# A change to a kernel

A Trainium2 kernel in raw Bass. Each change is traced through the code before it is run; then its result is given, and at the end why.

## The inputs

From the reference program:

~~~python
D_MODEL = 1024
BATCH = 1
SEQ = 128
DEPTH = 2
DEC_BATCH = 1
DEC_SEQ = 512
PAST_LEN = 128
GRID_W = 64
N_EVEN = (DEPTH + 1) // 2
N_ODD = DEPTH // 2
D_MIX = D_MODEL
D_A = D_MIX // 2
H_A = 4
DH_A = D_A // H_A
CHUNK = 128
D_RG = D_MIX // 2
H_RG = 8
BLK_RG = D_RG // H_RG
CONV_W = 4
RG_C = 8.0
HEAD_DIM = 64
N_HEADS = D_MIX // HEAD_DIM
N_KV = 4
GQA = N_HEADS // N_KV
WINDOW = 128
QBLK = 128
ROPE_BASE = 10000.0
D_FF = 4 * D_MODEL
N_MOD = 6
EPS = 1e-6
NEG_INF = -1e30
kernel_name = 'hybrid_dit_gmlp_rglru_swa_step'
~~~

The reference program's inputs, by name, type and shape:

~~~text
x_prompt: float32 [1, 128, 1024]
x_sample: float32 [1, 512, 1024]
c: float32 [1, 1024]
state_rglru: float32 [1, 1, 2, 512]
cache_k: float32 [1, 1, 128, 4, 64]
cache_v: float32 [1, 1, 128, 4, 64]
c_ctx: float32 [1024]
w_mod: float32 [2, 1024, 6144]
b_mod: float32 [2, 6144]
norm_mix_pre: float32 [2, 1024]
norm_mix_post: float32 [2, 1024]
norm_ffn_pre: float32 [2, 1024]
norm_ffn_post: float32 [2, 1024]
w_ffn_in: float32 [2, 1024, 4096]
w_ffn_out: float32 [2, 4096, 1024]
w_in_even: float32 [1, 1024, 2048]
w_out_even: float32 [1, 1024, 1024]
gmlp_norm: float32 [1, 512]
gmlp_ws: float32 [1, 4, 128, 128]
gmlp_bs: float32 [1, 4, 128]
rg_conv_w: float32 [1, 2, 4, 512]
rg_conv_b: float32 [1, 2, 512]
rg_wa: float32 [1, 2, 8, 64, 64]
rg_ba: float32 [1, 2, 512]
rg_wi: float32 [1, 2, 8, 64, 64]
rg_bi: float32 [1, 2, 512]
rg_lambda: float32 [1, 2, 512]
w_qkv: float32 [1, 1024, 1536]
w_out_odd: float32 [1, 1024, 1024]
attn_sink: float32 [1, 16]
~~~

## The kernel

This version passes the check below. Parts that the changes do not touch are left out, as marked.

~~~python
from contextlib import ExitStack
import numpy as np
import concourse.bass as bass
from concourse import mybir
P = 128
D = 1024
KD = D // P
TT = 5
TOK = TT * P
LAT = 4
FF = 4 * D
FC = FF // 512
HD = 64
NKV = 4
N_MOD = 6
RAWN = 2
RING = 6
# ... lines 18 to 21 left out
AWAY.update({(layer, c, half, kh): ("ff_first", "ff_second")[kh] for layer, c in ((0, 5), (1, 0), (1, 1), (1, 3), (1, 5))
             for half in (0, 1) for kh in (0, 1)})
# ... lines 24 to 30 stand in the diff
    n = dict(block=0, a=0, b=0, m=0)
    def load(kind, **spec):
# ... lines 33 to 35 left out
        loads.append(dict(kind=kind, first=n["block"], blocks=blocks, m=n["m"], **spec))
        n["block"] += blocks
        return len(loads) - 1
    def step(kind, uses_a=0, uses_b=0, uses_m=0, frees=0, **spec):
        s = dict(kind=kind, a=n["a"], b=n["b"], m=n["m"], split=[], **spec)
        n["a"] += uses_a
        n["b"] += uses_b
        n["m"] += uses_m
        if frees:
            done = n.setdefault("freed", 0)
            s["split"] = list(range(done + RING, done + RING + frees))
            n["freed"] = done + frees
        s["frees"] = frees
        steps.append(s)
        return s
    pend = []
    def flush():
        if pend:
            kind, layer, c, half, k = pend.pop()
            step(kind, uses_m=1, layer=layer, c=c, half=half, n=k)
    cb, nread, nvec = [0], [0], [0]
    def mod_load(layer, c, half):
        ld = load("mod", layer=layer, c=c, half=half, kh=0, n=nread[0], vec=None)
        load("mod", layer=layer, c=c, half=half, kh=1, n=nread[0], vec=None)
        return ld
    def mod(layer, c, half, ld=None):
        flush()
        if ld is None:
            ld = mod_load(layer, c, half)
        step("mod", uses_m=1, layer=layer, c=c, half=half, ld=ld, n=cb[0])
        pend.append(("modfin", layer, c, half, cb[0]))
        cb[0] += 1
        nread[0] += 1
    def apair(what, tile, src, col, ld=None, kh=0):
        if ld is None:
            ld = load("acols", src=src, col=col)
        step("A", uses_a=2, frees=2, what=what, tile=tile, j=loads[ld]["first"], kh=kh)
    def bgroup(what, nb, t, j, ph=None):
# ... lines 74 to 81 left out
    def P_(ph, t, parts=("post", "pre")):
        for part in parts:
# ... lines 84 to 87 left out
    def T_(ph, t, cut=True, groups=False):
        step("T", uses_m=0 if groups else 2, uses_b=2 if groups else 0, ph=ph, t=t, tm=n["m"], tb=n["b"] if groups else None, n=tcount[0])
        if cut:
            cut_()
    def cut_():
        of = next(s for s in reversed(steps) if s["kind"] == "T")
        step("cut", ph=of["ph"], t=of["t"], tm=of["tm"], tb=of["tb"], n=tcount[0])
        tcount[0] += 1 - of["ph"] % 2
    def normed(ph, t):
        behind = 3 if ph == 2 else 2
        early = ph == 2 and t == TT - 1
# ... lines 99 to 106 left out
    def gate_out(layer, c, half):
        step("gout", q=gate_no(layer, c, half))
# ... lines 109 to 111 left out
    def ffn(layer, fillers, ahead=None):
        fill = list(fillers)
        ph = 1 if layer == 0 else 3
        first_unit, done = 2 * n["block"], len(funits)
        n["block"] += FFN_BLOCKS
        last_out = [i for i, s in enumerate(steps) if s["kind"] == "B" and s["what"] == "wout" and s["ph"] == ph]
        w1_ld, w2_ld = {}, {}
        def w1_load(p):
            w1_ld[p] = load("w1s", layer=layer, p=p)
        def w2_load(p):
            w2_ld[p] = load("w2s", layer=layer, p=p)
        events = []
        def product(p, name):
            step("P", layer=layer, p=p, name=name, count=nproduct[0])
            nproduct[0] += 1
            events.append(len(steps) - 1)
# ... lines 128 to 173 stand in the diff
        for name in ("P1", "P6", "P2", "P5", "P7", "P4", "P3"):
            product(PAIRS - 1, name)
        for t in range(TT):
# ... lines 177 to 182 left out
            if ph + 1 < 4:
                normed(ph + 1, t)
# ... lines 185 to 240 stand in the diff
            s = steps[i]
            if s["kind"] == "P":
                s["unit"] = by_name[layer, s["p"], OPERANDS[s["name"]][0]]
# ... lines 244 to 249 stand in the diff
                s["units"] = [[by_name[layer, p, kt, nh] for p in (PAIRS - 2, PAIRS - 1) for kt in (0, 1)] for nh in (0, 1)]
# ... lines 251 to 257 left out
    ld = load("acols", src=("w_in",), col=1536)
# ... lines 259 to 280 left out
    fill = [(0, 2, 0), (0, 2, 1), (0, 3, 0), (0, 3, 1)]
    after = {("v", 0): [(rg, 0, 0)], ("v", 1): [(rg, 0, 1), (mod, *fill[0])], ("v", 2): [(root, 0)], ("v", 4): [(rg, 1, 0)],
             ("u", 0): [(rg, 1, 1), (step, "vroot"), (mod, *fill[1])], ("u", 1): [(root, 1)], ("u", 2): [(rg, 2, 0), (mod, *fill[2])],
             ("u", 3): [(rg, 2, 1)], ("u", 4): [(root, 2)]}
# ... lines 285 to 294 left out
    ld = load("acols", src=("w_in",), col=1024)
# ... lines 296 to 334 left out
    units = [(g, t) for t in range(TT) for g in range(NKV)]
    last = len(units) - 1
    def unit(kind, i, **uses):
        step(kind, n=i, g=units[i][0], t=units[i][1], **uses)
# ... lines 339 to 356 left out
        asked = n["m"] - 1
# ... lines 358 to 369 left out
    def keys_turned(t, group=None):
# ... lines 371 to 445 left out
    groups = [i for i, s in enumerate(steps) if s["kind"] == "B"]
    behind = {i: k for i, k in zip(groups, groups[1:]) if steps[i]["what"] == steps[k]["what"]}
    at = 0
# ... lines 449 to 459 left out
        place = last_inputs if i == first_gates else behind.get(i, i) if rank > 1 else i
# ... lines 461 to 468 left out
        at = max([at, place] + [mod_step[ld] for ld in ring[max(0, ring.index(owner[j]) - 9):max(0, ring.index(owner[j]) - (0 if loads[owner[j] - 1].get("away") else 1))] if ld in mod_step])
# ... lines 470 to 473 left out
OPERANDS = {"P1": ("A11", "B11"), "P2": ("A12", "B21"), "P3": ("S4", "B22"), "P4": ("A22", "T4"), "P5": ("S1", "T1"),
            "P6": ("S2", "T2"), "P7": ("S3", "T3")}
OUTPUT = {"P2": (0, 0), "P7": (1, 1), "P4": (1, 0), "P3": (0, 1)}
# ... lines 477 to 488 left out
def hybrid_step(nc, A):
    f32, f32r, bf16 = mybir.dt.float32, mybir.dt.float32r, mybir.dt.bfloat16
    ALU, ACT, AX = mybir.AluOpType, mybir.ActivationFunctionType, mybir.AxisListType
    LOADS, STEPS, FUNITS = schedule()
    ctx = ExitStack()
    with ctx:
# ... lines 495 to 499 left out
        def sem(name):
            return ctx.enter_context(nc.semaphore(name))
# ... lines 502 to 505 left out
        HH = sb("HH", [P, KD, TOK], f32r)
        HL = sb("HL", [P, KD, TOK], f32r)
        WHF = alias("WHF", [P, RING * 1024])
        WHU = alias("WHU", [P, UNITS, 512], f32r)
        WH = sb("WH", [P, RING, 1024], f32r)
        WLU = alias("WLU", [P, UNITS, 512], f32r)
        WL = sb("WL", [P, RING, 1024], f32r)
        RAW = sb("RAW", [P, RAWN, 2048])
        MX = alias("MX", [P, 2 * AS * TOK])
        MXR = alias("MXR", [P, 2 * AS * TOK], f32r)
# ... lines 516 to 521 left out
        HFR = alias("HFR", [P, 4 * HALF], f32r)
        HFF = alias("HFF", [P, 4 * HALF])
# ... lines 524 to 541 left out
        NS = sb("NS", [P, 8])
# ... lines 543 to 547 left out
        PS = ctx.enter_context(nc.psum_tensor("PS", [P, 8, 512], f32))
# ... lines 549 to 569 left out
        XCR = alias("XCR", [P, 2 * TOK], f32r)
# ... lines 571 to 574 left out
        FH = MXR[:, 0:4 * TOK].rearrange("p (s n) -> p s n", s=4)
        FL = MXR[:, 4 * TOK:8 * TOK].rearrange("p (s n) -> p s n", s=4)
        FZ = MX[:, 4 * TOK:8 * TOK].rearrange("p (s n) -> p s n", s=4)
        def quarter(v):
            return v.rearrange("p (k n) -> p k n", k=4)
        LATE = slice(HALF, TOK)
        HLF = EARLY_H[:, KD * TOK:2 * KD * TOK].rearrange("p (k n) -> p k n", k=KD)
        SHI = {"T1": HH[:, 0:4, LATE], "T2": quarter(XT[:, 0:4 * HALF]), "T3": quarter(XCR[:, :]), "T4": quarter(XT[:, 8 * HALF:12 * HALF])}
        SLO = {"T1": HL[:, 0:4, LATE], "T2": quarter(XT[:, 4 * HALF:8 * HALF]), "T3": quarter(HFR[:, :]), "T4": quarter(XT[:, 12 * HALF:16 * HALF])}
        SRAW = {"T1": HLF[:, 0:4, LATE], "T2": quarter(XTF[:, 4 * HALF:8 * HALF]), "T3": quarter(HFF[:, :]),
              "T4": quarter(XTF[:, 12 * HALF:16 * HALF])}
        MOVING = {"B11": (HH[:, 0:4, 0:HALF], HL[:, 0:4, 0:HALF]), "B21": (HH[:, 4:8, 0:HALF], HL[:, 4:8, 0:HALF]),
                  "B22": (HH[:, 4:8, LATE], HL[:, 4:8, LATE]), **{name: (SHI[name], SLO[name]) for name in SHI}}
        PAIR_COLS = (slice(0, 64), slice(64, 192), slice(192, HALF))
        PAIR_TILES = ((0, 2), (0, 1, 3), (1, 2, 4))
        ACCF = ACC.rearrange("p t n -> p (t n)")
        def raw_rows(t, kts):
            return ACC[:, t, P * kts[0]:P * kts[1]].rearrange("p (k n) -> p k n", n=P)
        def early_rows(c, kts):
            if c == 0:
                return raw_rows(0, kts)[:, :, 0:64]
            at = D * (c - 1) + P * kts[0] + 64
            both = ACCF[:, at:at + 2 * (D - 64)].rearrange("p (a m) -> p a m", a=2)[:, :, 0:512]
            return both.rearrange("p a (k n) -> p k a n", n=P)[:, :, :, 0:64]
        def late_rows(c, kts):
            return raw_rows(2, kts)[:, :, 64:P] if c == 0 else raw_rows(c + 2, kts)
        def in_pieces(v, c):
            return v if c == 0 else v.rearrange("p k (a n) -> p k a n", a=2)
        def token_cols(v, t):
            return v[:, :, P * t:P * t + P]
# ... lines 605 to 631 left out
        FF_LOADS = [[i for i, ld in enumerate(LOADS) if ld.get("away") == place] for place in ("ff_first", "ff_second")]
# ... lines 633 to 638 left out
        h0_mod, h0_hi, h0_lo = sem("h0_mod"), sem("h0_hi"), sem("h0_lo")
# ... lines 640 to 647 stand in the diff
        ff_hi, ff_lo = sem("ff_hi"), sem("ff_lo")
        a_ready = [sem(f"a_ready{i}") for i in range(2)]
        a_free = [sem(f"a_free{i}") for i in range(2)]
        b_ready = [sem(f"b_ready{i}") for i in range(2)]
# ... lines 652 to 679 left out
        PT_TILES, done = [], [0, 0]
# ... lines 681 to 688 left out
        def upto(eng, pair, n):
            eng.wait_ge(pair[n % 2], n // 2 + 1)
# ... lines 691 to 704 left out
        for s in STEPS:
# ... lines 706 to 713 stand in the diff
        LAST_OUT = [[s["b"] for s in STEPS if s["kind"] == "B" and s["what"] == "wout" and s["ph"] == ph][-1] for ph in (1, 3)]
# ... lines 715 to 744 left out
        def step_done(eng, s):
# ... lines 746 to 749 left out
            elif s["kind"] == "G2":
# ... lines 751 to 756 stand in the diff
            if j == 0:
# ... lines 758 to 763 left out
            for sh in (1, 2, 3):
                for lo, hi in ((0, P), (P, TOK)):
                    dst, src = (slice(lo + sh, hi), slice(lo, hi - sh)) if d == 0 else (slice(lo, hi - sh), slice(lo + sh, hi))
# ... lines 767 to 776 left out
        def pt_copies(eng, copy, i, who, kts):
            for q, (unit, kt, by, _) in enumerate(PT_TILES):
                if unit == i and by == who and kt in kts:
# ... lines 780 to 785 left out
                    copy(weights_t(i, kt), pt_bank(i, kt)).then_inc(pt_ready[who], 1)
        def w_view(ld, b):
            place = raw(ld)
# ... lines 789 to 792 left out
        def ring_view(buf, ld, j):
            k = LOADS[ld]["kind"]
# ... lines 795 to 800 stand in the diff
                BLOCK_LOAD[ld["first"] + b] = (i, b)
        def raw_arrived(eng, ld):
            if LOADS[ld].get("away") in ("ff_first", "ff_second"):
                which = int(LOADS[ld]["away"] == "ff_second")
                eng.wait_ge(ff_in[which], 16 * (FF_LOADS[which].index(ld) + 1))
            elif ld in EARLY:
                eng.wait_ge(early_in[ld], 16)
# ... lines 808 to 835 left out
        def turned(s, q):
            if s["tb"] is None:
                return m_bank(s["tm"] + q), s["tm"] + q, m_ready, m_free
            return PS[:, 4 + (s["tb"] + q) % 2, :], s["tb"] + q, b_ready, b_free
# ... lines 840 to 855 stand in the diff
        GATES = [nc.dram_tensor(f"gates{q}", (2, 512), f32).ap() for q in range(8)]
        block = ctx.enter_context(nc.Block())
        @block.sync
        def _(sp):
# ... lines 860 to 862 left out
            for i, ld in enumerate(LOADS):
                if i in EARLY:
                    place = ld.get("away")
# ... lines 866 to 923 left out
        def _(act):
            own = [0]
            def link(ins):
                own[0] += 1
                ins.then_inc(act_done, 1)
                act.wait_ge(act_done, own[0])
# ... lines 930 to 957 left out
            def turned_rows(s):
                ph, t = s["ph"], s["t"]
                v, layer = min(t, 1), ph // 2
                bank, u, ready, free = turned(s, 1)
                act.wait_ge(mod_done, 2 * ph + 2)
                upto(act, ready, u)
                for i in range(4):
                    f = 4 + i
# ... lines 966 to 988 stand in the diff
                    link(nc.scalar.activation(z, z, ACT.Relu))
                link(nc.scalar.activation(z, z, ACT.Square))
                nc.scalar.copy(FH[:, 2 * (p % 2) + f, out_cols(late)], z).then_inc(ff_hi, 1)
            for s in STEPS:
# ... lines 993 to 1050 left out
                elif k == "xt":
                    act.wait_ge(xt_mm, s["t"] + 1)
                    nc.scalar.copy(ACC[:, s["t"], 512:1024], xt_banks(s["t"])[1]).then_inc(xt_hi, 1)
                elif k == "h0":
                    f = s["f"]
                    act.wait_ge(h0_mod, f + 1)
                    nc.scalar.copy(HH[:, f, :].rearrange("p (t n) -> p t n", t=TT), first_h(f)).then_inc(h0_hi, 1)
                elif k == "cut" and s["ph"] % 2:
# ... lines 1059 to 1074 stand in the diff
                    ph, t, n_ = s["ph"], s["t"], s["n"]
                    v = min(s["t"], 1)
                    bank, u, ready, free = turned(s, 1)
# ... lines 1078 to 1201 left out
        def _(pool):
# ... lines 1203 to 1211 left out
            for s in STEPS:
# ... lines 1213 to 1238 left out
                if k == "cut" and s["ph"] % 2:
                    t, layer = s["t"], s["ph"] // 2
                    pool.wait_ge(f_hi[1], TT * layer + t + 1)
                    src = raw_rows(t, (4, 8))
                    nc.gpsimd.tensor_tensor(token_cols(HL[:, 4:8, :], t), src, token_cols(HH[:, 4:8, :], t).bitcast(f32), ALU.subtract)\
# ... lines 1244 to 1256 stand in the diff
                    cols = slice(t * P, t * P + P)
                    nc.gpsimd.tensor_tensor(HL[:, 4:8, cols], HF[:, 4:8, :], HH[:, 4:8, cols].bitcast(f32), ALU.subtract)\
# ... lines 1259 to 1261 left out
                for j, _ in s["split"]:
                    ld, b = BLOCK_LOAD[j]
                    pool.wait_ge(w_hi, nth(j) + 1)
                    for piece in (0, 1):
                        cut = (lambda v: v[:, 4 * piece:4 * piece + 4, :]) if LOADS[ld]["kind"] == "acols" else \
# ... lines 1267 to 1272 left out
                    nc.gpsimd.tensor_tensor(unit_view(WLU, u), unit_raw(u["ld"], u["of"]), unit_view(WHU, u).bitcast(f32), ALU.subtract)\
                        .then_inc(u_lo, 1)
        @block.vector
        def _(dve):
            own = [0]
            V_ = nc.vector
            def link(ins):
                own[0] += 1
                ins.then_inc(dve_done, 1)
                dve.wait_ge(dve_done, own[0])
# ... lines 1283 to 1302 left out
            def adds(s):
                for u in s.get("add", ()):
                    layer, p, name = u["layer"], *u["of"]
                    part = lambda what: unit_raw(u["ld"], (p, what))
                    if name == "S1":
                        raw_arrived(dve, u["ld"])
                        V_.tensor_tensor(part("S1"), part("S1"), part("A22"), ALU.add).then_inc(s_add, 1)
                        continue
                    dve.wait_ge(s_add, ADDS[layer, p, {"S2": "S1", "S3": "S2", "S4": "S2"}[name]])
                    dve.wait_ge(u_lo, NUMBER[layer, p, {"S2": "A11", "S3": "A22", "S4": "A12"}[name]] + 1)
                    if name == "S2":
                        V_.tensor_tensor(part("S2"), part("S1"), part("S2"), ALU.subtract).then_inc(s_add, 1)
                    else:
# ... lines 1316 to 1323 stand in the diff
                if s["ph"] % 2:
# ... lines 1325 to 1330 left out
            for s in STEPS:
# ... lines 1332 to 1436 left out
                elif k == "T":
                    ph, t = s["ph"], s["t"]
                    bank, u0, ready, free = turned(s, 0)
# ... lines 1440 to 1444 left out
                    for f in range(4):
                        ins = V_.tensor_scalar(ACC[:, t, P * f:P * f + P] if ph % 2 else HF[:, f, :], bank[:, P * f:P * f + P],
                                               MODC[:, layer, off + 1, f, v:v + 1], MODC[:, layer, off, f, v:v + 1], ALU.mult, ALU.add)
# ... lines 1448 to 1506 stand in the diff
                        dve.wait_ge(u2_made, g + 1)
                        V_.tensor_tensor(u2, bank, u2, ALU.add).then_inc(c12_made, 1)
# ... lines 1509 to 1515 left out
                        upto(dve, a_free, s["of"] + tile - pair[0])
# ... lines 1517 to 1596 left out
                    V_.tensor_copy(QS[:, i % 2, :], m_bank(u)).then_inc(m_free[u % 2], 1)
                elif k == "g":
                    b, acc = s["b"], ACC[:, s["t"], 512 * s["nh"]:512 * s["nh"] + 512]
                    upto(dve, b_ready, b)
                    if s["p"]:
                        V_.tensor_tensor(acc, acc, PS[:, 4 + b % 2, :], ALU.add).then_inc(b_free[b % 2], 1)
                    else:
                        V_.tensor_copy(acc, PS[:, 4 + b % 2, :]).then_inc(b_free[b % 2], 1)
                elif k == "G2":
                    for nh in (0, 1):
                        b, acc = s["b"] + nh, ACC[:, s["t"], 512 * nh:512 * nh + 512]
                        upto(dve, b_ready, b)
                        V_.tensor_tensor(acc, acc, PS[:, 4 + b % 2, :], ALU.add).then_inc(b_free[b % 2], 1)
# ... lines 1610 to 1676 left out
        def _(pe):
            MM = nc.tensor.matmul
            TR = nc.tensor.transpose
            def split3(out, w, x, first, last, reopens=False):
                (wh, wl), (xh, xl) = w, x
                MM(out, wh, xh, start=first, stop=False, skip_group_check=reopens)
                MM(out, wh, xl, start=False, stop=False, skip_group_check=reopens)
                return MM(out, wl, xh, start=False, stop=last, skip_group_check=reopens)
# ... lines 1685 to 1703 left out
            for s in STEPS:
# ... lines 1705 to 1764 left out
                elif k == "A":
# ... lines 1766 to 1769 left out
                    for i in (0, 1):
# ... lines 1771 to 1773 left out
                        wh = WH[:, j % RING, :].rearrange("p (k n) -> p k n", k=KD)
                        wl = WL[:, j % RING, :].rearrange("p (k n) -> p k n", k=KD)
# ... lines 1776 to 1778 left out
                                             kt == 0, kt == KD - 1)
# ... lines 1780 to 1825 stand in the diff
                    wh, wl = unit_view(WHU, u), unit_view(WLU, u)
                    xh, xl = MOVING[OPERANDS[name][1]]
                    for kt in range(4):
# ... lines 1829 to 1837 stand in the diff
                        pe.wait_ge(u_lo, u["number"] + 1)
                        ins = split3(PS[:, 4 + b % 2, :], (ff_tile(slot, t, 0), ff_tile(slot, t, 1)),
                                     (WHU[:, u["slot"], :], WLU[:, u["slot"], :]), kt == 0, kt == 1)
                    ins.then_inc(b_ready[b % 2], 1)
# ... lines 1842 to 1852 left out
                elif k == "B":
# ... lines 1854 to 1901 left out
                    ins.then_inc(b_ready[b % 2], 1)
                elif k == "G2":
                    t = s["t"]
                    for nh in (0, 1):
                        b = s["b"] + nh
# ... lines 1907 to 1913 stand in the diff
                        ins.then_inc(b_ready[b % 2], 1)
# ... lines 1915 to 2043 left out
    return dict(ident=np.eye(P, dtype=np.float32), sel=sel, mask=mask, rope=np.ascontiguousarray(rope))
# ... lines 2045 to 2055 left out
    A = {n: nc.dram_tensor(f"in_{n}", a.shape, mybir.dt.from_np(a.dtype), kind="ExternalInput").ap() for n, a in arrays.items()}
    for n, shape in outs.items():
        A[n] = nc.dram_tensor(f"out_{n}", shape, mybir.dt.float32, kind="ExternalOutput").ap()
# ... lines 2059 to 2063 left out
~~~

## The check

Each version is built for the chip and then run in the instruction-level simulator with its race detector on. The run must end, and the outputs must be finite and agree with the reference within bounds. A version can fail by a data race, a semaphore race, a deadlock, NaN or inf, wrong values, a read of memory that it has not written, or a refusal by the build. The simulator fills memory that was never written with NaN and refuses most reads of bytes that still belong to an earlier tile.

## Change 1, to the kernel above

~~~diff
--- before.py
+++ after.py
@@ -24,7 +24,7 @@
 HALF = TOK // 2
 PAIRS = FF // 256
 UNITS = 2 * RING
-FFN_BLOCKS = PAIRS * 11 // 2
+FFN_BLOCKS = 1 + (2 * 8 + (PAIRS - 2) * 11) // 2
 G_MIX, G_FFN, CW, CB, BA, BI, LAM, ST, BS, NCOL = 0, 16, 32, 64, 72, 80, 88, 96, 104, 108
 def schedule():
     loads, steps = [], []
@@ -128,46 +128,56 @@
         def group(p, q):
             step("g", uses_b=1, layer=layer, p=p, nh=q // TT, t=q % TT)
             events.append(len(steps) - 1)
+        def direct(p, f, part):
+            step("N", layer=layer, p=p, f=f, part=part)
+            events.append(len(steps) - 1)
         w1_load(0)
         w1_load(1)
-        product(0, "P1")
-        T_(ph, TT - 2, cut=False, groups=True)
+        asked = fill[0] + (mod_load(*fill.pop(0)),)
+        w2_load(0)
         step("norm", ph=ph, t=TT - 1)
-        cut_()
+        last_norm = len(steps) - 1
+        direct(0, 0, 0)
+        T_(ph, TT - 2, groups=True)
+        direct(0, 1, 0)
+        T_(ph, TT - 1, groups=True)
+        direct(1, 0, 0)
+        direct(1, 1, 0)
         step("comb", layer=layer, c=0)
-        product(1, "P1")
+        direct(0, 0, 1)
         step("comb", layer=layer, c=1)
-        T_(ph, TT - 1, groups=True)
-        product(0, "P2")
-        mod(*fill.pop(0))
-        w2_load(0)
+        direct(0, 1, 1)
         step("comb", layer=layer, c=2)
-        product(1, "P2")
-        step("comblo", layer=layer)
-        flush()
-        for name in ("P6", "P5", "P7", "P4", "P3"):
-            product(0, name)
-        for p in range(PAIRS - 2):
+        w1_load(2)
+        direct(1, 0, 1)
+        direct(1, 1, 1)
+        mod(*asked)
+        step("comb1", layer=layer)
+        for q in range(2 * TT):
+            group(0, q)
+            if q == 4:
+                flush()
+        for p in range(1, PAIRS - 2):
             asked = fill[0] + (mod_load(*fill.pop(0)),) if fill else None
+            w2_load(p)
             w1_load(p + 2)
-            w2_load(p + 1)
             q = 0
-            for name, ngroups in ((("P6", 0), ("P5", 2), ("P7", 3), ("P4", 3), ("P3", 2)) if p == 0 else
-                                  (("P1", 0), ("P6", 0), ("P2", 2), ("P5", 2), ("P7", 2), ("P4", 2), ("P3", 2))):
+            for name, ngroups in (("P1", 0), ("P6", 0), ("P2", 0), ("P5", 0), ("P7", 1), ("P4", 1), ("P3", 8)):
                 product(p + 1, name)
                 for _ in range(ngroups):
                     group(p, q)
                     q += 1
-                    if q == 2 and asked:
+                    if q == 3 and asked:
                         mod(*asked)
-                    elif q == 5:
+                    elif q == 7:
                         flush()
-            if p in (0, 1):
-                if p:
+            if p in (1, 2):
+                if p == 2:
                     gate_in(layer, 5, 0)
-                gate_out(layer, 5, p)
-            elif p == 2:
+                gate_out(layer, 5, p - 1)
+            elif p == 3:
                 gate_in(layer, 5, 1)
+        w2_load(PAIRS - 2)
         w2_load(PAIRS - 1)
         assert not fill and not pend
         first = bhalf(*ahead, 0) if ahead else None
@@ -185,56 +195,69 @@
             else:
                 P_(ph + 1, t)
         n["freed"] = n["block"] - (2 if ahead else 0)
-        order = [(0, "A11"), (0, "A12"), (1, "A11"), (1, "A12"), (0, "S2"), (0, "S1"), (0, "A22"), (0, "S4"), (0, "S3"),
-                 (1, "S2"), (1, "S1"), (1, "A22"), (0, 0, 0), (0, 1, 0), (1, "S4"), (1, "S3"), (0, 0, 1), (0, 1, 1)]
+        order = [(p, name) for p in (0, 1) for name in ("A11", "A12", "A21", "A22")] + [(0, kt, nh) for nh in (0, 1) for kt in (0, 1)]
         for p in range(2, PAIRS):
-            w2 = [(p - 1, kt, nh) for nh in (0, 1) for kt in (0, 1)] if p < PAIRS - 1 else [None] * 4
-            order += [(p, "A11"), (p, "A12"), (p, "S2"), w2[0], w2[1], (p, "S1"), (p, "A22"), (p, "S4"), w2[2], w2[3], (p, "S3")]
-        order = [o for o in order if o] + [(p, kt, nh) for nh in (0, 1) for p in (PAIRS - 2, PAIRS - 1) for kt in (0, 1)]
-        assert len(order) == 2 * FFN_BLOCKS
-        used = {}
+            order += [(p, name) for name in ("A11", "A12", "S2", "S1", "A22", "S4", "S3")]
+            if p < PAIRS - 1:
+                order += [(p - 1, kt, nh) for nh in (0, 1) for kt in (0, 1)]
+        order += [(p, kt, nh) for nh in (0, 1) for p in (PAIRS - 2, PAIRS - 1) for kt in (0, 1)]
+        assert len(order) == 2 * FFN_BLOCKS - 2
+        used, first_use = {}, {}
+        def uses(o, e):
+            used[o] = e
+            first_use.setdefault(o, e)
         for e, i in enumerate(events):
             s = steps[i]
             if s["kind"] == "P":
-                used[s["p"], OPERANDS[s["name"]][0]] = e
+                uses((s["p"], OPERANDS[s["name"]][0]), e)
+            elif s["kind"] == "N":
+                for k in ("1", "2"):
+                    uses((s["p"], f"A{s['f'] + 1}{k}"), e)
             elif s["kind"] == "g":
                 for kt in (0, 1):
-                    used[s["p"], kt, s["nh"]] = e
+                    uses((s["p"], kt, s["nh"]), e)
             else:
                 for p in (PAIRS - 2, PAIRS - 1):
                     for kt in (0, 1):
                         for nh in (0, 1):
-                            used[p, kt, nh] = e
-        place, before = {}, -2
-        ring_order = [x for p in range(PAIRS) for x in ([("w1", p)] + ([("w2", p - 1)] if p else []))] + [("w2", PAIRS - 1)]
+                            uses((p, kt, nh), e)
+        def holder(k):
+            return k - UNITS + (2 if k < 2 * UNITS - 2 else 0)
+        place, before = {}, -3
         ring_order = [("w1", 0), ("w1", 1)] + [x for p in range(PAIRS - 2) for x in (("w2", p), ("w1", p + 2))] + \
             [("w2", PAIRS - 2), ("w2", PAIRS - 1)]
         of_load = lambda o: ("w1", o[0]) if len(o) == 2 else ("w2", o[0])
+        NS = 8
         for k, o in enumerate(order):
-            if k < 4:
-                at = -2 + k // 2
+            if k < 8:
+                at = -3 + k // 2
             else:
-                at = max(before + 1, 0)
+                at = before if before < NS and (k < 2 or place[order[k - 2]] < before) else before + 1
                 if k >= UNITS:
-                    at = max(at, used[order[k - UNITS]])
+                    at = max(at, used[order[holder(k)]])
                 r = ring_order.index(of_load(o))
                 if r > 1:
-                    at = max(at, max(place[x] for x in place if of_load(x) == ring_order[r - 2]) + 3)
-                if o[-1] in ("S2", "S3", "S4") and o[0] > 1:
+                    freed = max(place[x] for x in place if of_load(x) == ring_order[r - 2])
+                    at = max(at, freed + (4 if freed < NS else 6))
+                if o[-1] in ("S4", "S3"):
+                    cycle = NS + 2 * TT + 17 * (o[0] - 3)
+                    at = max(at, cycle + 9 if o[0] > 2 else NS + 1)
+                if o[-1] in ("S2", "S3", "S4"):
                     at = max(at, place[o[0], {"S2": "A11", "S3": "A22", "S4": "A12"}[o[1]]] + 2)
             place[o] = before = min(at, len(events) - TT)
-        index = lambda e: events[e] if e >= 0 else last_out[7 + e + 2]
+            assert place[o] < first_use[o], (o, place[o], first_use[o])
+        index = lambda e: events[e] if e >= 0 else {-3: last_out[7], -2: last_out[8], -1: last_norm}[e]
         for k, o in enumerate(order):
-            u = dict(layer=layer, slot=(first_unit + k) % UNITS, number=done + k, ld=w1_ld[o[0]] if len(o) == 2 else w2_ld[o[0]], of=o)
+            u = dict(layer=layer, slot=(first_unit + k + (2 if k >= UNITS else 0)) % UNITS, number=done + k, ld=w1_ld[o[0]] if len(o) == 2 else w2_ld[o[0]], of=o)
             if k >= UNITS:
-                u["after"] = steps[events[used[order[k - UNITS]]]]
+                u["after"] = steps[events[used[order[holder(k)]]]]
             else:
                 u["after"] = steps[last_out[TT - 1 if k < 4 else -1]]
             funits.append(u)
             steps[index(place[o])].setdefault("cast", []).append(u)
             if o[-1] in ("S2", "S3", "S4"):
-                steps[index(max(place[o] - 1, -1))].setdefault("add", []).append(u)
-            elif o[-1] == "A11":
+                steps[index(place[o] - 1)].setdefault("add", []).append(u)
+            elif o[-1] == "A12" and o[0] > 1:
                 steps[index(place[o])].setdefault("add", []).append(dict(layer=layer, ld=u["ld"], of=(o[0], "S1")))
         by_name = {(u["layer"], *u["of"]): u for u in funits}
         for e, i in enumerate(events):
@@ -244,6 +267,9 @@
                 if s["name"] in OUTPUT:
                     late = {"P4": 1, "P3": 0}.get(s["name"], 2) if s["p"] == PAIRS - 1 else 2
                     steps[events[e + late]].setdefault("rest", []).append((s["p"], s["name"]))
+            elif s["kind"] == "N":
+                s["units"] = [by_name[layer, s["p"], f"A{s['f'] + 1}{k}"] for k in (1, 2)]
+                steps[events[e + 1]].setdefault("rest", []).append((s["p"], (s["f"], s["part"])))
             elif s["kind"] == "g":
                 s["units"] = [by_name[layer, s["p"], kt, s["nh"]] for kt in (0, 1)]
             else:
@@ -640,8 +666,9 @@
         w_hi, w_lo, w_used, mod_read = sem("w_hi"), sem("w_lo"), sem("w_used"), sem("mod_read")
         u_hi, u_lo, s_add = sem("u_hi"), sem("u_lo"), sem("s_add")
         x_out, x_back = [sem(f"x_out{t}") for t in range(TT)], [sem(f"x_back{t}") for t in range(TT)]
+        n_done, n_read = sem("n_done"), sem("n_read")
         f_hi, f_lo = [sem(f"f_hi{i}") for i in range(2)], [sem(f"f_lo{i}") for i in range(2)]
-        t_add, t_hi, t_lo, t_last = sem("t_add"), sem("t_hi"), sem("t_lo"), sem("t_last")
+        t_add, t_hi, t_lo = sem("t_add"), sem("t_hi"), sem("t_lo")
         p_done, s1_copied, c11_read = sem("p_done"), sem("s1_copied"), sem("c11_read")
         u2_made, u3_made, c22_made, c21_made, c12_made = (sem("u2_made"), sem("u3_made"), sem("c22_made"), sem("c21_made"),
                                                           sem("c12_made"))
@@ -706,8 +733,10 @@
             for u in s.get("add", ()):
                 ADDS[(u["layer"], *u["of"])] = len(ADDS) + 1
         GROUP_B = {(s["layer"], s["p"]): s["b"] for s in STEPS if s["kind"] == "g"}
-        RESTS = {(s["layer"], s["p"], s["name"]): k + 1 for k, s in
-                 enumerate(s for s in STEPS if s["kind"] == "P" and s["name"] in OUTPUT)}
+        RESTS = {}
+        for s in STEPS:
+            if s["kind"] == "N" or s["kind"] == "P" and s["name"] in OUTPUT:
+                RESTS[s["layer"], s["p"], s["name"] if s["kind"] == "P" else (s["f"], s["part"])] = len(RESTS) + 1
         TURNS = {(s["ph"], s["t"]): s for s in STEPS if s["kind"] == "T"}
         LAST_TURNS = {s["t"]: s["m"] + 1 for s in STEPS if s["kind"] == "T" and s["ph"] == 2}
         LAST_GATES = [s["a"] + 1 for s in STEPS if s["kind"] == "A" and s["what"] == "gate"][-1]
@@ -751,6 +780,8 @@
                 upto(eng, b_ready, s["b"] + 1)
             elif s["kind"] == "g":
                 upto(eng, b_ready, s["b"])
+            elif s["kind"] == "N":
+                eng.wait_ge(n_done, DIRECTS[s["layer"], s["p"], s["f"], s["part"]])
             elif s["kind"] == "P":
                 eng.wait_ge(p_done, s["count"] + 1)
         def conv(eng, V_, link, d, j):
@@ -795,6 +826,7 @@
             if k == "acols":
                 return buf[:, j % RING, :].rearrange("p (k n) -> p k n", k=KD)
             return buf[:, j % RING, :]
+        DIRECTS = {(s["layer"], s["p"], s["f"], s["part"]): i + 1 for i, s in enumerate(s for s in STEPS if s["kind"] == "N")}
         BLOCK_LOAD = {}
         for i, ld in enumerate(LOADS):
             for b in range(ld["blocks"]):
@@ -840,16 +872,28 @@
         def unit_raw(ld, of):
             if len(of) == 3:
                 return raw(ld).rearrange("p (k n) -> p k n", k=2)[:, of[1], 512 * of[2]:512 * of[2] + 512]
-            f, k = {"A11": (0, 0), "A12": (0, 1), "S1": (1, 0), "A22": (1, 1), "S2": (0, 0), "S3": (1, 1), "S4": (0, 1)}[of[1]]
+            f, k = {"A11": (0, 0), "A12": (0, 1), "A21": (1, 0), "S1": (1, 0), "A22": (1, 1), "S2": (0, 0), "S3": (1, 1), "S4": (0, 1)}[of[1]]
             return raw(ld).rearrange("p (k n) -> p k n", k=KD)[:, 4 * k:4 * k + 4, P * f:P * f + P]
         def unit_view(buf, u):
             v = buf[:, u["slot"], :]
             return v.rearrange("p (k n) -> p k n", k=4) if len(u["of"]) == 2 else v
         def out_cols(late):
             return slice(HALF * late, HALF * late + HALF)
-        def bank_of(name, p):
-            b = {"P1": 2 if p == 1 else 0, "P2": 2 if p == 1 else 0, "P6": 1, "P7": 1, "P5": 2, "P3": 2, "P4": 3}[name]
-            return PS[:, b, 0:HALF]
+        def bank_of(name):
+            return PS[:, {"P1": 0, "P2": 0, "P6": 1, "P7": 1, "P5": 2, "P3": 2, "P4": 3}[name], 0:HALF]
+        DIRECT = (slice(0, 2 * P), slice(2 * P, TOK))
+        NP = PAIRS - 2
+        def direct_bank(s):
+            if s["part"] == 0:
+                return PS[:, s["p"], 256 * s["f"]:256 * s["f"] + 256]
+            return PS[:, 2 * (1 - s["p"]) + s["f"], 0:TOK - 256]
+        def outputs_done(layer, p, t):
+            return RESTS[layer, p, ("P4" if t < 2 else "P3") if p > 1 else (1, int(t > 1))]
+        def output(slot, name):
+            if name in OUTPUT:
+                f, late = OUTPUT[name]
+                return slot + f, out_cols(late)
+            return slot + name[0], DIRECT[name[1]]
         def modc(layer, c):
             return MODC[:, layer, {0: 0, 1: 1, 3: 2, 4: 3}[c], :, :]
         XD = nc.dram_tensor("xd", (TT, P, D), f32).ap()
@@ -966,23 +1010,18 @@
                     ins = nc.scalar.activation(ACC[:, t, P * f:P * f + P], bank[:, P * i:P * i + P], ACT.Identity,
                                                scale=MODC[:, layer, 3, f, v:v + 1], bias=MODC[:, layer, 2, f, v:v + 1])
                 ins.then_inc(free[u % 2], 1)
-                if t < 3:
-                    upto(act, free, u - 1)
-                    src = raw_rows(t, (0, 4))
-                    if t == 2:
-                        nc.scalar.copy(HH[:, 0:4, 2 * P:HALF], src[:, :, 0:64]).then_inc(f_hi[0], 1)
-                    else:
-                        nc.scalar.copy(token_cols(HH[:, 0:4, :], t), src).then_inc(f_hi[0], 1)
+                upto(act, free, u - 1)
+                nc.scalar.copy(token_cols(HH[:, 0:4, :], t), raw_rows(t, (0, 4))).then_inc(f_hi[0], 1)
                 upto(act, free, u)
                 src = raw_rows(t, (4, 8))
                 nc.scalar.copy(token_cols(HH[:, 4:8, :], t), src).then_inc(f_hi[1], 1)
             def squared(layer, p, name):
                 f, late = OUTPUT[name]
-                g = PAIRS * layer + p
+                g = NP * layer + p - 2
                 z = FZ[:, 2 * (p % 2) + f, out_cols(late)]
                 if name == "P2":
                     act.wait_ge(p_done, PRODUCTS[layer, p, "P2"])
-                    nc.scalar.activation(z, bank_of("P2", p), ACT.Relu).then_inc(c11_read, 1)
+                    nc.scalar.activation(z, bank_of("P2"), ACT.Relu).then_inc(c11_read, 1)
                     act.wait_ge(c11_read, g + 1)
                 else:
                     act.wait_ge({"P7": c22_made, "P4": c21_made, "P3": c12_made}[name], g + 1)
@@ -1059,16 +1098,28 @@
                     turned_rows(TURNS[s["ph"], s["t"]])
                 elif k == "comb":
                     layer, c = s["layer"], s["c"]
-                    for i, name in enumerate(("T2", "T1", "T3", "T4")):
-                        act.wait_ge(t_add, 12 * layer + 4 * c + 4)
+                    for i, name in enumerate(("T3", "T2", "T4")):
+                        act.wait_ge(t_add, 12 * layer + 3 * c + i + 1)
+                        if name == "T3":
+                            act.wait_ge(t_add, 12 * layer + 3 * c + 2)
                         nc.scalar.copy(SHI[name][:, :, PAIR_COLS[c]], SRAW[name][:, :, PAIR_COLS[c]]).then_inc(t_hi, 1)
+                elif k == "comb1":
+                    act.wait_ge(t_add, 12 * s["layer"] + 12)
+                    nc.scalar.copy(SHI["T1"], SRAW["T1"]).then_inc(t_hi, 1)
+                elif k == "N":
+                    out, cols = output(2 * s["p"], (s["f"], s["part"]))
+                    act.wait_ge(n_done, DIRECTS[s["layer"], s["p"], s["f"], s["part"]])
+                    z = FZ[:, out, cols]
+                    nc.scalar.activation(z, direct_bank(s), ACT.Relu).then_inc(n_read, 1)
+                    act.wait_ge(n_read, DIRECTS[s["layer"], s["p"], s["f"], s["part"]])
+                    link(nc.scalar.activation(z, z, ACT.Square))
+                    nc.scalar.copy(FH[:, out, cols], z).then_inc(ff_hi, 1)
                 elif k == "P":
                     layer, p, name = s["layer"], s["p"], s["name"]
                     if name == "P1":
                         act.wait_ge(p_done, s["count"] + 1)
-                        if p > 1:
-                            upto(act, b_ready, GROUP_B[layer, p - 2])
-                        nc.scalar.copy(FZ[:, 2 * (p % 2) + 1, out_cols(0)], bank_of("P1", p)).then_inc(s1_copied, 1)
+                        upto(act, b_ready, GROUP_B[layer, p - 2])
+                        nc.scalar.copy(FZ[:, 2 * (p % 2) + 1, out_cols(0)], bank_of("P1")).then_inc(s1_copied, 1)
                     elif name in OUTPUT:
                         squared(layer, p, name)
                 elif k == "cut":
@@ -1244,13 +1295,14 @@
                         .then_inc(f_lo[1], 1)
                 elif k == "comb":
                     layer, c = s["layer"], s["c"]
-                    for i, name in enumerate(("T2", "T1", "T3", "T4")):
-                        if c == 2 and i < 2:
-                            continue
-                        pool.wait_ge(t_hi, 12 * layer + 4 * c + i + 1)
+                    for i, name in enumerate(("T3", "T2", "T4")):
+                        pool.wait_ge(t_hi, 10 * layer + 3 * c + i + 1)
                         part = PAIR_COLS[c]
                         nc.gpsimd.tensor_tensor(SLO[name][:, :, part], SRAW[name][:, :, part], SHI[name][:, :, part].bitcast(f32), ALU.subtract)\
                             .then_inc(t_lo, 1)
+                elif k == "comb1":
+                    pool.wait_ge(t_hi, 10 * s["layer"] + 10)
+                    nc.gpsimd.tensor_tensor(SLO["T1"], SRAW["T1"], SHI["T1"].bitcast(f32), ALU.subtract).then_inc(t_lo, 1)
                 elif k == "cut":
                     t = s["t"]
                     pool.wait_ge(h_hi, 2 * s["n"] + 2)
@@ -1316,8 +1368,7 @@
                         V_.tensor_tensor(part(name), part(name), part("S2"), ALU.subtract).then_inc(s_add, 1)
             def rests(s):
                 for p, name in s.get("rest", ()):
-                    f, late = OUTPUT[name]
-                    slot, cols = 2 * (p % 2) + f, out_cols(late)
+                    slot, cols = output(2 * (p % 2), name)
                     dve.wait_ge(ff_hi, RESTS[s["layer"], p, name])
                     V_.tensor_tensor(FL[:, slot, cols], FZ[:, slot, cols], FH[:, slot, cols].bitcast(f32), ALU.subtract).then_inc(ff_lo, 1)
             def y_in_acc(s):
@@ -1448,59 +1499,51 @@
                     ins.then_inc(free[u0 % 2], 1)
                 elif k == "cut" and s["ph"] % 2:
                     t, layer = s["t"], s["ph"] // 2
-                    if t < 3:
-                        dve.wait_ge(f_hi[0], 3 * layer + t + 1)
-                        src = raw_rows(t, (0, 4))
-                        if t == 2:
-                            V_.tensor_tensor(HL[:, 0:4, 2 * P:HALF], src[:, :, 0:64], HH[:, 0:4, 2 * P:HALF].bitcast(f32), ALU.subtract)\
-                                .then_inc(f_lo[0], 1)
-                        else:
-                            V_.tensor_tensor(token_cols(HL[:, 0:4, :], t), src, token_cols(HH[:, 0:4, :], t).bitcast(f32), ALU.subtract)\
-                                .then_inc(f_lo[0], 1)
+                    dve.wait_ge(f_hi[0], TT * layer + t + 1)
+                    V_.tensor_tensor(token_cols(HL[:, 0:4, :], t), raw_rows(t, (0, 4)), token_cols(HH[:, 0:4, :], t).bitcast(f32), ALU.subtract)\
+                        .then_inc(f_lo[0], 1)
                 elif k == "cut":
                     cols = slice(s["t"] * P, s["t"] * P + P)
                     dve.wait_ge(h_hi, 2 * s["n"] + 1)
                     V_.tensor_tensor(HL[:, 0:4, cols], HF[:, 0:4, :], HH[:, 0:4, cols].bitcast(f32), ALU.subtract).then_inc(h_lo[0], 1)
                 elif k == "comb":
                     layer, c = s["layer"], s["c"]
-                    ph, n0, part = 2 * layer + 1, 12 * layer + 4 * c, PAIR_COLS[c]
+                    ph, n0, part = 2 * layer + 1, 12 * layer + 3 * c, PAIR_COLS[c]
                     for t in PAIR_TILES[c]:
                         for q in (0, 1):
                             _, u, _, free = turned(TURNS[ph, t], q)
                             upto(dve, free, u)
                     early, late = (lambda k: early_rows(c, k)), (lambda k: late_rows(c, k))
                     z = {name: SRAW[name][:, :, part] for name in SRAW}
-                    V_.tensor_tensor(in_pieces(z["T1"], c), in_pieces(late((0, 4)), c), early((0, 4)), ALU.subtract).then_inc(t_add, 1)
+                    V_.tensor_tensor(z["T3"], late((4, 8)), late((0, 4)), ALU.subtract).then_inc(t_add, 1)
                     for t in (0, 1, 2):
                         dve.wait_ge(x_out[t], 16 * (layer + 1))
                     dve.wait_ge(t_add, n0 + 1)
-                    V_.tensor_tensor(z["T2"], late((4, 8)), z["T1"], ALU.subtract).then_inc(t_add, 1)
-                    V_.tensor_tensor(z["T3"], late((4, 8)), late((0, 4)), ALU.subtract).then_inc(t_add, 1)
+                    V_.tensor_tensor(in_pieces(z["T2"], c), in_pieces(z["T3"], c), early((0, 4)), ALU.add).then_inc(t_add, 1)
                     for t in (3, 4):
                         dve.wait_ge(x_out[t], 16 * (layer + 1))
                     dve.wait_ge(t_add, n0 + 2)
                     V_.tensor_tensor(in_pieces(z["T4"], c), early((4, 8)), in_pieces(z["T2"], c), ALU.subtract).then_inc(t_add, 1)
-                elif k == "comblo":
-                    layer, part = s["layer"], PAIR_COLS[2]
-                    for i, name in enumerate(("T2", "T1")):
-                        dve.wait_ge(t_hi, 12 * layer + 8 + i + 1)
-                        dve.wait_ge(t_add, 12 * layer + 12)
-                        V_.tensor_tensor(SLO[name][:, :, part], SRAW[name][:, :, part], SHI[name][:, :, part].bitcast(f32), ALU.subtract)\
-                            .then_inc(t_last, 1)
+                elif k == "comb1":
+                    layer = s["layer"]
+                    dve.wait_ge(n_done, 8 * layer + 8)
+                    for c in (0, 1, 2):
+                        V_.tensor_tensor(in_pieces(SRAW["T1"][:, :, PAIR_COLS[c]], c), in_pieces(late_rows(c, (0, 4)), c), early_rows(c, (0, 4)),
+                                         ALU.subtract).then_inc(t_add, 1)
                 elif k == "P":
                     layer, p, name = s["layer"], s["p"], s["name"]
-                    g, slot = PAIRS * layer + p, 2 * (p % 2)
+                    g, slot = NP * layer + p - 2, 2 * (p % 2)
                     s1, c22, u2 = FZ[:, slot + 1, out_cols(0)], FZ[:, slot + 1, out_cols(1)], FZ[:, slot, out_cols(1)]
                     if name in ("P6", "P7", "P4", "P3"):
                         dve.wait_ge(p_done, s["count"] + 1)
-                        bank = bank_of(name, p)
+                        bank = bank_of(name)
                     if name == "P6":
                         dve.wait_ge(s1_copied, g + 1)
                         V_.tensor_tensor(u2, bank, s1, ALU.add).then_inc(u2_made, 1)
                     elif name == "P7":
                         V_.tensor_tensor(s1, bank, s1, ALU.add).then_inc(u3_made, 1)
                         dve.wait_ge(u3_made, g + 1)
-                        V_.tensor_tensor(c22, bank_of("P5", p), s1, ALU.add).then_inc(c22_made, 1)
+                        V_.tensor_tensor(c22, bank_of("P5"), s1, ALU.add).then_inc(c22_made, 1)
                     elif name == "P4":
                         V_.tensor_tensor(s1, bank, s1, ALU.add).then_inc(c21_made, 1)
                     elif name == "P3":
@@ -1780,46 +1823,28 @@
                         ins.then_inc(a_ready[a % 2], 1)
                 elif k == "P":
                     layer, p, name = s["layer"], s["p"], s["name"]
-                    g, out = PAIRS * layer + p, bank_of(name, p)
-                    if name == "P1":
-                        if p == 0:
-                            pe.wait_ge(f_lo[0], 3 * layer + 3)
-                        if g == 0:
-                            upto(pe, a_free, s["a"] - 2)
-                            upto(pe, a_free, s["a"] - 1)
-                        if g and p != 1:
-                            pe.wait_ge(c11_read, PAIRS * layer + (1 if p == 2 else p))
-                        if p == 1 and layer:
-                            pe.wait_ge(c12_made, PAIRS)
+                    g, out = NP * layer + p - 2, bank_of(name)
+                    first = p == 2
+                    if name == "P1" and first:
+                        pe.wait_ge(n_read, 8 * layer + 7)
+                    elif name == "P1":
+                        pe.wait_ge(c11_read, g)
                     elif name == "P2":
-                        if p == 0:
-                            pe.wait_ge(f_lo[1], TT * layer + 3)
                         pe.wait_ge(s1_copied, g + 1)
+                    elif name == "P6" and first:
+                        pe.wait_ge(n_read, 8 * layer + 8)
+                        pe.wait_ge(t_lo, 10 * layer + 8)
                     elif name == "P6":
-                        if p == 0:
-                            pe.wait_ge(t_lo, 10 * layer + 5)
-                            pe.wait_ge(t_last, 2 * layer + 1)
-                        if g:
-                            pe.wait_ge(u3_made, g)
+                        pe.wait_ge(u3_made, g)
+                    elif name == "P5" and first:
+                        pe.wait_ge(t_lo, 10 * layer + 10)
                     elif name == "P5":
-                        if p == 0:
-                            pe.wait_ge(t_lo, 10 * layer + 6)
-                            pe.wait_ge(t_last, 2 * layer + 2)
-                            pe.wait_ge(c11_read, PAIRS * layer + 2)
-                        if g:
-                            pe.wait_ge(c12_made, g)
+                        pe.wait_ge(c12_made, g)
                     elif name == "P7":
-                        if p == 0:
-                            pe.wait_ge(t_lo, 10 * layer + 9)
                         pe.wait_ge(u2_made, g + 1)
-                    elif name == "P4":
-                        if p == 0:
-                            pe.wait_ge(t_lo, 10 * layer + 10)
-                        if g:
-                            pe.wait_ge(c21_made, g)
+                    elif name == "P4" and not first:
+                        pe.wait_ge(c21_made, g)
                     elif name == "P3":
-                        if p == 0:
-                            pe.wait_ge(f_lo[1], TT * layer + 5)
                         pe.wait_ge(c22_made, g + 1)
                     u = s["unit"]
                     pe.wait_ge(u_lo, u["number"] + 1)
@@ -1829,9 +1854,33 @@
                         ins = split3(out, (wh[:, kt, :], wl[:, kt, :]), (xh[:, kt, :], xl[:, kt, :]),
                                      kt == 0 and name not in ("P2", "P7", "P3"), kt == 3, name in ("P2", "P7", "P3"))
                     ins.then_inc(p_done, 1)
+                elif k == "N":
+                    layer, p, f, part = s["layer"], s["p"], s["f"], s["part"]
+                    if (p, f, part) == (0, 0, 0) and layer == 0:
+                        upto(pe, a_free, s["a"] - 2)
+                        upto(pe, a_free, s["a"] - 1)
+                    elif (p, f, part) == (0, 0, 0):
+                        pe.wait_ge(c11_read, NP)
+                        pe.wait_ge(u3_made, NP)
+                        pe.wait_ge(c12_made, NP)
+                        pe.wait_ge(c21_made, NP)
+                    if (p, part) == (1, 1):
+                        pe.wait_ge(n_read, 8 * layer + (2, 4)[f])
+                    if p == 0 and f == 0:
+                        for half in (0, 1):
+                            pe.wait_ge(f_lo[half], TT * layer + (2, 5)[part])
+                    out = direct_bank(s)
+                    for i in (0, 1):
+                        u = s["units"][i]
+                        pe.wait_ge(u_lo, u["number"] + 1)
+                        wh, wl = unit_view(WHU, u), unit_view(WLU, u)
+                        for kt in range(4):
+                            xh, xl = HH[:, 4 * i + kt, DIRECT[part]], HL[:, 4 * i + kt, DIRECT[part]]
+                            ins = split3(out, (wh[:, kt, :], wl[:, kt, :]), (xh, xl), (i, kt) == (0, 0), (i, kt) == (1, 3))
+                    ins.then_inc(n_done, 1)
                 elif k == "g":
                     layer, p, t, b = s["layer"], s["p"], s["t"], s["b"]
-                    pe.wait_ge(ff_lo, RESTS[layer, p, "P4" if t < 2 else "P3"])
+                    pe.wait_ge(ff_lo, outputs_done(layer, p, t))
                     b_acquire(b)
                     for kt in (0, 1):
                         u, slot = s["units"][kt], 2 * (p % 2) + kt
@@ -1907,7 +1956,7 @@
                         b_acquire(b)
                         for kt in range(4):
                             u = s["units"][nh][kt]
-                            pe.wait_ge(ff_lo, RESTS[s["layer"], PAIRS - 2 + kt // 2, "P4" if t < 2 else "P3"])
+                            pe.wait_ge(ff_lo, outputs_done(s["layer"], PAIRS - 2 + kt // 2, t))
                             pe.wait_ge(u_lo, u["number"] + 1)
                             ins = split3(PS[:, 4 + b % 2, :], (ff_tile(kt, t, 0), ff_tile(kt, t, 1)),
                                          (WHU[:, u["slot"], :], WLU[:, u["slot"], :]), kt == 0, kt == 3)
~~~

### Trace

1. The diff, in order.
- `FFN_BLOCKS` becomes 1 + (16 + 14·11)//2 = 86 with PAIRS = 16.
- `ffn` gains `direct` ("N") steps and "comb1". "comblo" goes, products run only for p ≥ 2, and the group order changes.
- The cast order, `holder`, `place` and slots are rewritten. A21 becomes a unit.
- New semaphores `n_done` and `n_read`; `t_last` is removed. `RESTS`, `DIRECTS`, `unit_raw`, `bank_of`, `direct_bank` and `output` are changed or added.
- ACT: the odd cut now covers all five tiles, comb copies three names, comb1 copies T1, and "N" squares.
- Pool: comb subtracts three names, comb1 subtracts T1.
- DVE: comb makes T3, T2, T4; comb1 makes T1 in three pieces.
- PE: product waits are rewritten, "N" runs 8 groups a layer, and g/G2 take their wait from `outputs_done`.

2. Unit count. The order holds 8 + 4 units for p = 0, 1, then 14·7 + 13·4 = 150, then 8, giving 170. `2 * FFN_BLOCKS - 2` is 170, so this assert holds. For k ≥ 12 the slot skips two. `holder(k)` is k−10 for k < 22 and k−12 from 22 on. Unit 12 has slot first+14, which is first+2 mod 12, the slot of unit 2 = holder(12). Unit 21 has slot first+23 = first+11, the slot of unit 11. Unit 22 has slot first+24 = first+0, and holder(22) = 10 has slot first+10. That looks wrong at first.

3. Correction for step 2. Unit 10 has slot first+10 and unit 20 has slot first+22, also first+10. Slots first+0 and first+1 were left by units 0 and 1 and are skipped at k = 12. Unit 22 lands on first+0, where the last holder is unit 0. With `UNITS = 2 * RING` = 12, `holder(22)` is 22−12+0 because 2·12−2 = 22, so it gives 10. Unit 10's use is later than unit 0's: unit 10 is (0,0,1), used by the p = 0 groups, and unit 0 is A11 of p = 0, used by direct(0,0,1). The wait is later than needed, hence safe. Unit 24 has slot first+2 and holder 12, exact. The ring is sound here; the placement assert depends on a long event list and nothing printed contradicts it.

4. `t_add` counts. Comb gives 3 for each of 3 pieces and comb1 gives 3, so 12 a layer; comb1's ACT waits for 12·layer+12. `t_hi` is 9+1 = 10 a layer. In layer 1 Pool waits for 10+3c+i+1 and ACT for 12+3c+i+1; both match the producers. `t_lo` is 10: T2's last piece is number 8, which P6 waits for, and T1 is 10, which P5 waits for. P7 (T3, number 7) and P4 (T4, number 9) follow in PE order. These close.

5. Does comb1 overwrite HH/HL while directs read them? `SRAW["T1"]` is `HLF[:, 0:4, LATE]`, and the directs read HL over all 640 columns. `dve.wait_ge(n_done, 8 * layer + 8)` puts all eight directs first. ACT's write to HH comes after `t_add` 12, which follows that wait. Closed.

6. Are raw operands still being read when Pool overwrites them? `SLO["T3"]` is `quarter(HFR[:, :])` and `SRAW["T3"]` is `quarter(HFF[:, :])`; `SLO["T2"]` and `SRAW["T2"]` are XT and XTF at the same 4·HALF:8·HALF. The lo write is therefore in place. DVE order at layer 0, c = 0: T3 written (`t_add` 1), T2 = T3 + early (2), T4 = early − T2 (3). T3's raw is read by the T2 add. ACT for T3 waits for 1 and then for 2, so Pool's overwrite of T3, behind `t_hi` 1, follows that read. T3 is closed by the extra wait.

7. The same question for T2. ACT's i = 1 pass waits only for `t_add` 0+0+1+1 = 2, copies SHI T2 and raises `t_hi` to 2. Pool waits for `t_hi` 2 and writes `SLO["T2"][:, :, 0:64]`. DVE's T4 reads `in_pieces(z["T2"], c)` over the same bytes, and it comes after `dve.wait_ge(x_out[t], 16)` for t = 3, 4 and `t_add` 2. Its completion is `t_add` 3. Neither Pool's wait nor ACT's T2 wait includes 3; only ACT's later T4 copy does. So Pool's write and DVE's read are unordered. At c = 1 ACT waits for 5 and T4 gives 6; at c = 2 they are 8 and 9. The same gap stands in each piece and in layer 1. The removed line waited for all four adds (`4 * c + 4`) before any copy.

8. PSUM of the directs. `direct_bank` at part 0 is bank p, columns 256f to 256f+255, so (0,0,0) and (0,1,0) share bank 0, and (1,0,0) and (1,1,0) share bank 1. After (1,0,0) raises `n_done` to 3, ACT reads bank 1 with Relu. PE meanwhile starts (1,1,0) in bank 1; the only `n_read` wait in PE's N branch is for `(p, part) == (1, 1)`. The Trainium skill's PSUM page says a TensorE write and a ScalarE read of one bank and quadrant collide even at disjoint columns. A second unordered pair therefore stands here. The second `start` clears only bits, after the first group has ended, so the sums themselves stand.

9. Part 1: (0,f,1) uses banks 2 and 3; (1,f,1) uses banks 0 and 1 and waits for `n_read` 2 and 4. Orders 1 to 4 are (0,0,0), (0,1,0), (1,0,0), (1,1,0), so both readers are covered. P1 at p = 2 waits for 7 (bank 0, direct (1,0,1)), and P6 for 8 (bank 1). These match.

10. The p = 0 groups write ACC on DVE after comb1's reads on DVE. ScalarE, VectorE and GpSimdE queues are strict FIFO by the skill, and no result of comb1 is needed there. No deadlock cycle shows in the printed waits.

11. Weighing. The T2 overwrite has no ordering edge in any of the six comb pieces, and the shared direct banks add another unordered pair. Wrong values could follow from the T2 race, but a race detector should meet the missing order first. The forecast is a data race, most likely Pool's write of `SLO["T2"]` against DVE's T4 read.

Verdict before the run: it fails with a data race (chance of passing: 6 in 100).

### Result

The version failed with a data race.

~~~text
PsumBankConflict: PSUM bank conflict (core 0): Activation READ(PS) and the earlier PE WRITE(PS) both use PSUM bank 0, partitions 0-31, and nothing orders them: the earlier instruction is PE instruction #1170 and engine Activation is only synchronized with PE instructions through #1138.
Prior Instruction I-9238 :  PE Matmult out=[dt.float32@PS_set+256:[[4096, 128], [1, 256]]] in=[dt.float32r@HH_set+4480:[[5120, 128], [1, 256]], dt.float32r@WLU_set+1920:[[6144, 128], [1, 128]]] start_tensor_calc=False stop_tensor_calc=True tile_size=(128, 128) tile_position=(0, 0)  update:S[n_done]++1
Current Instruction I-810 : ACT Activation wait:S[n_done]>=1 out=[dt.float32@MX_set+2560:[[7680, 128], [1, 256]]] in=[dt.float32@PS_set:[[4096, 128], [1, 256]], 0, 1, 0] func=ActivationFunctionType.Relu  update:S[n_read]++1
~~~

## Trying a fix

Step 8 found it: PE #1170 at `PS_set+256` is direct (0,1,0), and the Relu behind `n_done` 1 reads (0,0,0), both in bank 0. A repair gives part 0 four banks, with `n_read` waits before reuse. Step 7's T2 overwrite is mended too.

~~~diff
--- before.py
+++ after.py
@@ -885,7 +885,5 @@
         NP = PAIRS - 2
         def direct_bank(s):
-            if s["part"] == 0:
-                return PS[:, s["p"], 256 * s["f"]:256 * s["f"] + 256]
-            return PS[:, 2 * (1 - s["p"]) + s["f"], 0:TOK - 256]
+            return PS[:, 2 * s["p"] + s["f"], 0:TOK - 256 if s["part"] else 256]
         def outputs_done(layer, p, t):
             return RESTS[layer, p, ("P4" if t < 2 else "P3") if p > 1 else (1, int(t > 1))]
@@ -1100,7 +1098,5 @@
                     layer, c = s["layer"], s["c"]
                     for i, name in enumerate(("T3", "T2", "T4")):
-                        act.wait_ge(t_add, 12 * layer + 3 * c + i + 1)
-                        if name == "T3":
-                            act.wait_ge(t_add, 12 * layer + 3 * c + 2)
+                        act.wait_ge(t_add, 12 * layer + 3 * c + (2 if name == "T3" else 3))
                         nc.scalar.copy(SHI[name][:, :, PAIR_COLS[c]], SRAW[name][:, :, PAIR_COLS[c]]).then_inc(t_hi, 1)
                 elif k == "comb1":
@@ -1865,6 +1861,6 @@
                         pe.wait_ge(c12_made, NP)
                         pe.wait_ge(c21_made, NP)
-                    if (p, part) == (1, 1):
-                        pe.wait_ge(n_read, 8 * layer + (2, 4)[f])
+                    if part == 1:
+                        pe.wait_ge(n_read, 8 * layer + 2 * p + f + 1)
                     if p == 0 and f == 0:
                         for half in (0, 1):
~~~

Each part 0 direct has its own bank, and each part 1 direct reuses the same bank behind `n_read` 1 to 4. P1's wait for 7 and P6's for 8 cover the last readers of all four banks. T2's copy now follows the T4 read, so Pool's overwrite does too. No count changes. The new risks are earlier use of banks 2 and 3, and left-out users of `HFF` or `MX` that the first fault hid. Chance of passing: 72 in 100.

The patched version failed with a data race.

~~~text
RaceCondition: Single-core race (core 0)
WRITE(ACC) without proper synchronization with prior op READ(ACC) which is DVE instruction #326, but this WRITE is only synchronized with DVE instructions through #321.
Prior Instruction I-5289 : DVE TensorTensor wait:S[n_done]>=8 out=[dt.float32@EARLY_H_set+5440:[[10240, 128], [640, 4], [1, 64]]] in=[dt.float32@ACC_set+2112:[[5120, 128], [128, 4], [1, 64]], dt.float32@ACC_set:[[5120, 128], [128, 4], [1, 64]]] op=AluOpType.subtract  update:S[t_add]++1
Current Instruction I-5293 : DVE TensorCopy wait:S[b_ready0]>=13 out=[dt.float32@ACC_set:[[5120, 128], [1, 512]]] in=[dt.float32@PS_set+2048:[[4096, 128], [1, 512]]]  update:S[b_free0]++1
~~~

### A second try, on top of the first

The bank conflict is gone; the second unordered pair, which it hid, is step 10's. DVE #326 is a T1 subtract of `comb1`, behind `n_done` 8, reading `ACC_set`+2112 and `ACC_set`. The write is the p = 0 branch of `g`, a `tensor_copy` of bank 4 into columns 0 to 511 of `ACC`. It waits only for `b_ready0`. PE raises that after `ff_lo` and `u_lo`, and neither needs `comb1`'s adds, so the order known ends at #321. Step 10 leaned on queue order, but the check wants a completion. The change moved T1 behind the directs, next to the groups, with nothing waiting for its `t_add`. All three pieces read `ACC`, in both layers. One DVE wait for `t_add` 12 * layer + 12 after the loop covers every piece and every group.

~~~diff
--- before.py
+++ after.py
@@ -1527,4 +1527,5 @@
                         V_.tensor_tensor(in_pieces(SRAW["T1"][:, :, PAIR_COLS[c]], c), in_pieces(late_rows(c, (0, 4)), c), early_rows(c, (0, 4)),
                                          ALU.subtract).then_inc(t_add, 1)
+                    dve.wait_ge(t_add, 12 * layer + 12)
                 elif k == "P":
                     layer, p, name = s["layer"], s["p"], s["name"]
~~~

Each comb raises `t_add` three times and `comb1` three times, so 12 a layer is reached by instructions already issued on DVE: no deadlock, and the wait covers every read of `ACC` before the first group writes it. Layer 1's adds come after the wait, so they cannot fill its count. The remaining risk is another same-engine pair later in the FFN, or a left-out reader of `MX`, `HFF` or the raw ring. Chance of passing: 77 in 100.

The patched version passed the check.

The run confirms that the ACC wait lets the version pass the check; on a chip nothing was run. The patch cures both reported faults. The T2 wait follows from the code, but no run tested it alone. The second try says that nothing waits for T1's `t_add`; that is wrong, since ACT's `comb1` waits for 12 * layer + 12. What was missing is such a wait on the way to DVE's p = 0 group writes. Part 1 of p = 0 gives up its start before ACT's reads, and DVE holds its groups until the T1 adds complete. P1's wait for 7 is more than bank 0 needs; direct (0,0,1) is 5.

## Why change 1 failed

The rule for the first fault is in its message and in the Trainium skill's PSUM page: two engines may not access one bank and the same partitions without order, even at disjoint columns. Before the change no directs existed. Products that shared a bank followed one another behind a wait for the reader: `s1_copied`, `u2_made` or `c22_made` before a product that adds to the bank, and `c11_read`, `u3_made`, `c12_made` or `c21_made` before a bank was started anew. A chip would be harmed whenever the two overlap in time: the skill states that a TensorE write against a ScalarE read raises `PSUM_COLLISION` and can return wrong data.

The second fault has another rule: for two compute instructions on DVE, the check counts an earlier read as ordered before a write only when a wait or an explicit drain covers the read's completion. Before the change T1 was made in `comb`, and DVE itself waited for `t_add` 12·layer+12 in "comblo", ahead of its first group write. The change removed that wait with "comblo", and the last patch puts it back behind T1's new place. No run shows whether a chip would be harmed by this pair: both instructions stand in DVE's one in-order queue, so this wait may only give the check the completion that it asks for.

The trace in hindsight. Step 8 decided the first fault: it notes that (0,0,0) and (0,1,0) share bank 0 and that no `n_read` wait covers the read, though it works the bank 1 pair instead. Step 11 is false where it names "most likely Pool's write of `SLO["T2"]` against DVE's T4 read"; neither message names it. Step 7's race follows from the code: ACT's T2 copy needs only `t_add` 3c+2 while T4 is 3c+3. No run reported it, and the patched version has T2 wait for 3c+3. Step 10 was not enough: it rests on queue order for `comb1`'s reads of ACC before the p = 0 groups' writes, and the second run refused exactly that pair. The counts in steps 2 to 4 and 9 recompute as written (170 units, `t_hi` and `t_lo` 10 a layer). The unit placement assert rested on an uncounted event list; the build got past it.

To carry over. When a change packs two matmul outputs into halves of one PSUM bank, check that a wait orders the second matmul and the other engine's read of the first half, whichever comes first; disjoint columns give no protection. When it moves a read later, check that the next write of those bytes is still ordered after it by a wait or, on the same engine, an explicit drain; this check asks for such an order on the same engine too.
